# A change to a kernel

A Trainium2 kernel in Tile. Each change is traced through the code before it is run; then its result is given, and at the end why.

## The inputs

From the reference program:

~~~python
D_MODEL = 1024
BATCH = 1
SEQ = 1024
DEPTH = 1
HEAD_DIM = 64
ATTN_HEADS = 8
ATTN_W = ATTN_HEADS * HEAD_DIM
CONV_W = 256
MEM_HEADS = 4
MEM_W = MEM_HEADS * HEAD_DIM
MIX_W = ATTN_W + CONV_W + MEM_W
N_MEM = 256
DILATED_PATTERNS = ((128, 1), (512, 4), (2048, 16))
ROPE_THETA = 500000.0
ROT_DIM = HEAD_DIM // 4
CONV_K = 31
FFN_CONV_K = 3
D_FF = 2816
IN_COLS = 3 * ATTN_W + 2 * CONV_W + MEM_W
SPLITS = (ATTN_W, 2 * ATTN_W, 3 * ATTN_W, 3 * ATTN_W + 2 * CONV_W)
NORM_EPS = 1e-6
NEG_INF = -1e30
kernel_name = "hybrid_dilated_conformer_memory_block"
_drawn_inputs = setup_inputs
def setup_inputs(seed: int = 0) -> dict:
    key = jax.random.key(seed)
    ks = jax.random.split(key, 24)
    f32 = jnp.float32
    def nrm(k, shape, scale):
        return jax.random.normal(k, shape, f32) * scale
    def gain(k, shape):
        return 1.0 + 0.02 * jax.random.normal(k, shape, f32)
    offsets = jax.random.randint(ks[2], (BATCH, 1), 0, 1024, dtype=jnp.int32)
    positions = (jnp.arange(SEQ, dtype=jnp.int32)[None, :] + offsets).astype(jnp.int32)
    return {
        "x": nrm(ks[0], (BATCH, SEQ, D_MODEL), 1.0),
        "mem": nrm(ks[1], (BATCH, N_MEM, D_MODEL), 1.0),
        "positions": positions,
        "mix_norm_g": gain(ks[3], (DEPTH, D_MODEL)),
        "mem_norm_g": gain(ks[4], (DEPTH, D_MODEL)),
        "w_in": nrm(ks[5], (DEPTH, D_MODEL, IN_COLS), D_MODEL ** -0.5),
        "w_mem_kv": nrm(ks[6], (DEPTH, D_MODEL, 2 * MEM_W), D_MODEL ** -0.5),
        "q_norm_g": gain(ks[7], (DEPTH, HEAD_DIM)),
        "k_norm_g": gain(ks[8], (DEPTH, HEAD_DIM)),
        "mq_norm_g": gain(ks[9], (DEPTH, HEAD_DIM)),
        "mk_norm_g": gain(ks[10], (DEPTH, HEAD_DIM)),
        "conv_dw_w": nrm(ks[11], (DEPTH, CONV_K, CONV_W), CONV_K ** -0.5),
        "conv_dw_b": nrm(ks[12], (DEPTH, CONV_W), 0.02),
        "conv_ln_g": gain(ks[13], (DEPTH, CONV_W)),
        "conv_ln_b": nrm(ks[14], (DEPTH, CONV_W), 0.02),
        "w_out": nrm(ks[15], (DEPTH, MIX_W, D_MODEL), MIX_W ** -0.5),
        "ffn_norm_g": gain(ks[16], (DEPTH, D_MODEL)),
        "w_up": nrm(ks[17], (DEPTH, D_MODEL, 2 * D_FF), D_MODEL ** -0.5),
        "ffn_dw_w": nrm(ks[18], (DEPTH, FFN_CONV_K, 2 * D_FF), FFN_CONV_K ** -0.5),
        "ffn_dw_b": nrm(ks[19], (DEPTH, 2 * D_FF), 0.02),
        "w_down": nrm(ks[20], (DEPTH, D_FF, D_MODEL), D_FF ** -0.5),
    }
def setup_inputs(seed=0):
    import zlib
    import numpy as np
    out = dict(_drawn_inputs(seed))
    spreads = {}
    factors = {'mix_norm_g': 7.666,
     'mem_norm_g': 8.0,
     'q_norm_g': 8.0,
     'k_norm_g': 8.0,
     'mq_norm_g': 8.0,
     'mk_norm_g': 8.0,
     'conv_dw_b': 33.774,
     'conv_ln_g': 39.736,
     'conv_ln_b': 43.016,
     'ffn_norm_g': 14.155,
     'ffn_dw_b': 14.051}
    for name, (base, spread) in spreads.items():
        noise = np.random.default_rng([zlib.crc32(name.encode()), seed]).standard_normal(out[name].shape)
        drawn = base * np.exp(spread * noise) if base else spread * noise
        out[name] = __import__('jax').numpy.asarray(drawn.astype(out[name].dtype))
    for name, factor in factors.items():
        out[name] = (out[name] * factor).astype(out[name].dtype)
    return out
~~~

## The kernel

This version passes the check below. Parts that the changes do not touch are left out, as marked.

~~~python
from fractions import Fraction
from itertools import count as count_up
import numpy as np
import concourse.bass as bass
import concourse.tile as tile
from concourse import mybir
F = mybir.dt.float32
R = mybir.dt.float32r
I32 = mybir.dt.int32
AF = mybir.ActivationFunctionType
OP = mybir.AluOpType
AX = mybir.AxisListType.X
PSUM = bass.MemoryType.PSUM
DRAM = bass.MemoryType.DRAM
S, D = 1024, 1024
NT = S // 128
KT = D // 128
FF = 2816
NF = FF // 128
EPS = 1e-6
MAGIC = 12582912.0
BIG = 19
KINDS = (("early", 19), ("x", 3), ("conv", 5), ("qk", 6), ("prob", 12), ("v", 2), ("pt", 2), ("u", 1), ("mx_part", 2),
         ("q_m", 2))
KEPT = dict(qk=4, prob=4, v=2, pt=2, u=1, mx_part=2, conv=3)
ORDER = "q0 kv g0 g1 v0 q1 v1 q2 m q3".split()
HEAD0 = 2
PACE = (1, 2)
EARLY = 12
PRIOS = {"softmax_weights": 1000, "memory_values": -60, "memory_heads": 60, "add_out": 200}
ROUNDS = [[0], [4, 5], [1, 6], [7], [2], [3]]
def constants():
# ... lines 33 to 49 left out
        scale = Fraction(2) ** (2 + 12 * (i + 1))
        part = Fraction(int(rest * scale), 1) / scale
        parts.append(np.float32(float(part)))
        rest -= part
    row = np.tile(np.r_[inv, np.array(parts, np.float32)], (128, 1))
    c["small"] = np.concatenate([np.eye(128, dtype=np.float32), row], axis=1)
    return c
class Steps:
    def __init__(self, tc):
        self.tc = tc
        self.kinds, self.left, self.room, self.freed, self.work = {}, {}, {}, [], []
        self.kept, self.used = {}, {}
    def kind(self, name, pool, count, tag=None, bufs=None):
        self.kinds[name] = pool, tag or name, bufs or count
        self.left[name], self.used[name] = count, 0
        self.room.setdefault(tag or name, bufs or count)
    def take(self, name):
        pool, tag, bufs = self.kinds[name]
        meant = [n - self.used[other] for other, n in self.kept.items() if other != name and self.kinds[other][1] == tag]
        if not self.left[name] or self.room[tag] <= sum(n for n in meant if n > 0):
            return False
        self.use(name, 1)
        return True
    def use(self, name, n):
        self.left[name] -= n
        self.used[name] += n
        self.room[self.kinds[name][1]] -= n
    def new(self, name, shape, dtype=F):
        while not self.take(name):
            yield
        pool, tag, bufs = self.kinds[name]
        return pool.tile(shape, dtype, name=name, tag=tag, bufs=bufs)
    def several(self, n, name, shape, dtype=F):
        tiles = []
        for _ in range(n):
            tiles.append((yield from self.new(name, shape, dtype)))
        return tiles
    def free(self, *names):
        self.freed += names
    def start(self, *work):
        self.work += work
    def tick(self):
        for name in self.freed:
            self.use(name, -1)
        self.freed = []
        done = []
        for w in self.work[:]:
            with self.tc.high_priority(offset=PRIOS.get(w.__name__, 0)):
                if next(w, self) is self:
                    done.append(w)
        self.work = [w for w in self.work if w not in done]
def block(tc, a, out):
    nc = tc.nc
    pe, act, dve, pool, sp = nc.tensor, nc.scalar, nc.vector, nc.gpsimd, nc.sync
    def f32(ap):
        return ap.bitcast(F)
    def passes(n):
        return [(k, i, j) for k in n for i, j in ((0, 0), (0, 1), (1, 0))]
    def natural(t):
        return t.rearrange("p (q s r) -> p q r s", r=4, s=16)
    def classed(t):
        return t.rearrange("p (q r s) -> p q r s", r=4, s=16)
    cpool = tc.alloc_tile_pool(name="consts", bufs=1)
    dpool = tc.alloc_tile_pool(name="scratch", bufs=1, space=DRAM)
    small = cpool.tile([128, 141], F, name="small")
    ident, inv, tau = small[:, 0:128], small[:, 128:136], small[:, 136:141]
    sp.dma_start(small, a["c_small"])
    identr = cpool.tile([128, 128], R, name="identr")
    dve.tensor_copy(identr, ident)
    expo = cpool.tile([128, 4], F, name="expo")
    pool.memset(expo, -0.5)
    def rsqrt(dst, src, scale):
        pool.tensor_scalar(dst, src, scale, EPS, OP.mult, OP.add)
        pool.tensor_tensor(dst, dst, expo[:, : dst.shape[1]], OP.pow)
    qk_d = [dpool.tile([128, 4, S], F, name=f"qk_d{p}") for p in range(4)]
    v_d = [dpool.tile([S, 4, 128], F, name=f"v_d{c}") for c in range(2)]
    vr_d = [dpool.tile([4, 256, 4, 128], F, name=f"vr_d{c}") for c in range(2)]
    qm_d = dpool.tile([128, 4, S], F, name="qm_d")
    km_d = dpool.tile([128, 4, 256], F, name="km_d")
    vm_d = dpool.tile([256, 4, 128], F, name="vm_d")
    m_d = dpool.tile([128, 8, 2, S], F, name="m_d")
    stored = {}
    def count(key):
        stored[key] = stored.get(key, 0) + 1
    st = Steps(tc)
    psp = tc.alloc_tile_pool(name="psum", bufs=1, space=PSUM)
    for name, n in (("proj", 2), ("turn", 2), ("s", 2), ("o", 1), ("z", 1)):
        st.kind(name, psp, n)
    at = tc.alloc_tile_pool(name="attention", bufs=1, side="right")
# ... lines 139 to 142 left out
    masks = at.tile([128, 4, 256], F, name="masks")
    zero = at.tile([128, 1], F, name="zero")
    pool.memset(zero, 0.0)
    mixed, kind_of, keeping = {}, {}, []
    def room_for(k):
        if not keeping:
            return "mx_part"
        before = [j for ks in ROUNDS[: round_of[k]] for j in ks if j not in kind_of]
        for name in keeping:
            if st.left[name] - 2 * len(before) >= 2:
                return name
        return None
    round_of = {k: n for n, ks in enumerate(ROUNDS) for k in ks}
    def new_mixed(k):
        while not room_for(k):
            yield
        kind_of[k] = room_for(k)
        return (yield from st.several(2, kind_of[k], [128, S], R))
    def finish_mixed(k, parts):
        if kind_of[k] == "mx_part":
            for i, t in enumerate(parts):
                sp.dma_start(m_d[:, k, i], f32(t))
            st.free("mx_part", "mx_part")
            del kind_of[k]
            count(("mixed", k))
        else:
            mixed[k] = parts
    def scores(t, ps, mask, nm, den):
        dve.tensor_tensor_reduce(t, ps, mask, -0.125, 3.0e38, OP.add, OP.min, nm)
        act.activation(t, t, AF.Exp, bias=nm, scale=-1.0, accum_out=den)
    def scores_of(n, blocks):
        probs, waiting = [], []
        for u in range(0, n + 2, 2):
# ... lines 176 to 180 left out
            if u < n:
# ... lines 182 to 184 left out
                for i in range(2):
                    q, ks, mask, nm, den = blocks(u + i)
                    for j in range(2):
                        pe.matmul(ps[:, i], q, ks[j], start=(j == 0), stop=(j == 1))
                    waiting.append((prob[:, u % 4 + i], ps[:, i], mask, nm, den))
                    probs.append(prob[:, u % 4 + i])
                yield
# ... lines 192 to 208 left out
    def gather(ps, terms):
        n = len(terms)
        for i, (c0, c1, val, pr) in enumerate(terms):
            pe.matmul(ps[:, c0:c1], val, pr, start=(i == 0), stop=(i == n - 1))
    def split_mixed(k, parts, src, cut=slice(None)):
        hi, lo = (t[:, cut] for t in parts)
        act.activation(natural(hi), classed(src), AF.Copy)
        yield
        dve.tensor_tensor(natural(lo), classed(src), f32(natural(hi)), OP.subtract)
# ... lines 218 to 221 left out
        w, wd, rows = ww[:, 0:2], ww[:, 2:4], ww[0:8].rearrange("p a b -> p (a b)")
        w2 = yield from st.new("w2", [16, 8, 2, 4])
        wc = yield from st.new("wc", [128, 16])
        ps = yield from st.new("z", [128, 512])
# ... lines 226 to 255 left out
        ps = yield from st.new("z", [128, 512])
# ... lines 257 to 264 left out
        ps = yield from st.new("z", [128, 512])
# ... lines 266 to 379 left out
        n, adder = (2, dve) if h == 7 else (1, pool)
        cuts = [slice(S // n * i, S // n * (i + 1)) for i in range(n)]
        for cut in cuts:
# ... lines 383 to 409 left out
        for half in range(2):
# ... lines 411 to 413 left out
                def blocks(u):
                    c0 = 512 * half + 128 * u
                    return (qs[o][:, c0 : c0 + 128], [kms[o][:, i] for i in range(2)], zero.to_broadcast([128, 256]),
                            stat[:, 0, u : u + 1], stat[:, 1, u : u + 1])
# ... lines 418 to 433 left out
        ps = yield from st.new("o", [128, 512])
# ... lines 435 to 440 left out
        dst = pairs[to : to + 64]
# ... lines 442 to 453 left out
    wpool = tc.alloc_tile_pool(name="weights", bufs=1)
    for name, n in (("w_raw", 2), ("w_hi", 8), ("w_lo", 8)):
        st.kind(name, wpool, n)
    pw = tc.alloc_tile_pool(name="projections", bufs=1)
    with tc.tile_pool(name="p1", bufs=1, side="right") as p1:
# ... lines 459 to 461 left out
        hnT = [[pw.tile([128, 4, KT, 128], R, name=f"hnT{h}{i}") for i in range(2)] for h in range(2)]
        def by_row(src, name):
            t = yield from st.new("early", [128, D])
            sp.dma_start(t, bass.AP(tensor=src.tensor, offset=0, ap=[[0, 128], [1, D]]))
            return t
        class Chunk:
            def __init__(self, src, c0, n=1, step=256):
                self.src, self.c0, self.n, self.step, self.parts = src, c0, n, step, {}
        chunk_no = count_up()
# ... lines 471 to 529 left out
        ss = p1.tile([128, 16], F, name="ss")
        rs = p1.tile([128, 16], F, name="rs")
        def norm_rows(src, kind, g, col, parts, by_class):
            xn = yield from st.new("early", [128, D])
            act.activation(xn, src, AF.Square, accum_out=ss[:, col : col + 1])
# ... lines 535 to 540 left out
            for half in range(2):
# ... lines 542 to 548 left out
                yield
        def evacuate_rows(ps, col, hi, lo, by_class):
            if by_class:
                ps = ps.rearrange("p k (e s r) -> p (k e) r s", r=4, s=16)
                hi, lo = (t.rearrange("p k (e r s) -> p (k e) r s", r=4, s=16) for t in (hi, lo))
            act.activation(hi, ps, AF.Copy)
            dve.tensor_tensor(lo, ps, f32(hi), OP.subtract)
            st.free("s")
            count(("norm", col))
            yield
        memT = [[], []]
        xs = []
        def load_x(first, n):
            for b in range(first, first + n):
                t = yield from st.new("x", [128, D])
                sp.dma_start(t, a["x"][0, 128 * b : 128 * b + 128, :])
                xs.append(t)
# ... lines 566 to 595 left out
        rot_c = p1.tile([128, 8, 2, 16], F, name="rot_c")
        rot_s = p1.tile([128, 8, 2, 16], F, name="rot_s")
        gg = p1.tile([128, 2, 64], F, name="gg")
        room = at.tile([128, 1024], F, name="room", tag="big", bufs=BIG)
# ... lines 600 to 602 left out
        def rotary():
# ... lines 604 to 628 left out
            def fraction(t, w):
                for _ in range(2):
                    dve.tensor_scalar(w, t, MAGIC, MAGIC, OP.add, OP.subtract)
                    dve.tensor_tensor(t, t, w, OP.subtract)
                    yield
            for i, name in enumerate(("q_norm_g", "k_norm_g", "mq_norm_g", "mk_norm_g")):
                sp.dma_start(gains[:, i], bass.AP(tensor=a[name].tensor, offset=0, ap=[[0, 128], [1, 64]]))
            yield from fraction(turn, whole)
            dve.tensor_tensor(turn[:, 0:5], turn[:, 0:5], turn[:, 5:10], OP.add)
            dve.tensor_tensor(turn[:, 1:3], turn[:, 1:3], turn[:, 3:5], OP.add)
            dve.tensor_tensor(turn[:, 1], turn[:, 1], turn[:, 2], OP.add)
            dve.tensor_tensor(tot[:, 0], turn[:, 0], turn[:, 1], OP.add)
            dve.tensor_scalar(tot[:, 1], tot[:, 0], 1.0, 0.25, OP.mult, OP.add)
            yield from fraction(tot, whole[:, 0:2])
            dve.tensor_scalar(tot, tot, -0.5, 0.5, OP.max, OP.min)
            yield
            act.activation(sc, tot, AF.Sin, scale=6.2831845)
            yield
            sin, cos = (sc[:, i].rearrange("p (b f) -> p b f", f=8) for i in range(2))
            sin2 = whole.rearrange("p a b -> p (a b)")[:, 0:128].rearrange("p (b f) -> p b f", f=16)
            pool.tensor_scalar(sin2[:, :, 0:8], sin, 1.0, 0.0, OP.mult, OP.add)
            pool.tensor_scalar(sin2[:, :, 8:16], sin, -1.0, 0.0, OP.mult, OP.add)
            for i in range(2):
                for half in range(2):
                    cut = slice(8 * half, 8 * half + 8)
                    g = gains[:, i : i + 1, cut].to_broadcast([128, 8, 8])
                    dve.tensor_tensor(rot_c[:, :, i, cut], cos, g, OP.mult)
                    dve.tensor_tensor(rot_s[:, :, i, cut], sin2[:, :, cut], g, OP.mult)
            dve.tensor_tensor(gg, gains[:, 0:4:2], gains[:, 1:4:2], OP.mult)
            st.free("early", "early", "early")
            count("rotary")
        cwT = p1.tile([128, 2, 34], F, name="cwT")
        def small_constants():
# ... lines 662 to 670 left out
            for i in range(2):
                pe.transpose(ps[:, i, :34], cw[:, 128 * i : 128 * i + 128], ident[:34, :34])
            yield
            dve.tensor_copy(cwT, ps[:, :, :34])
            st.free("z", "early")
            count("constants")
        def heads(ps, g, keys, rot, dst, key):
            raw = yield from st.new("raw", [128, 4, 64])
            sq = yield from st.new("sq", [128, 4, 64])
            act.activation(raw.rearrange("p h d -> p (h d)"), ps[:, :256], AF.Copy)
            act.activation(sq, raw, AF.Square)
            st.free("proj")
            yield
            s4 = yield from st.new("s4", [128, 4])
            r4 = yield from st.new("r4", [128, 4])
            dve.tensor_reduce(s4, sq, AX, OP.add)
            st.free("sq")
            while not stored.get("rotary"):
                yield
            if keys is not None:
                n, d0 = 4 - keys, 16 if rot is not None else 0
                dve.tensor_tensor(raw[:, keys:, d0:], raw[:, keys:, d0:],
                                  gg[:, g : g + 1, d0:].to_broadcast([128, n, 64 - d0]), OP.mult)
            yield
            rsqrt(r4, s4, 1.0 / 64)
            st.free("s4")
            if rot is not None:
                t1 = yield from st.new("t1", [128, 4, 16])
                t2 = yield from st.new("t2", [128, 4, 16])
                pair = raw[:, :, 0:16].rearrange("p (i h) d -> p i h d", i=2)
                for t, table in ((t1, rot_c), (t2, rot_s)):
                    pool.tensor_tensor(t.rearrange("p (i h) d -> p i h d", i=2), pair,
                                       table[:, rot, :, None, :].to_broadcast([128, 2, 2, 16]), OP.mult)
                pool.tensor_tensor(raw[:, :, 0:8], t1[:, :, 0:8], t2[:, :, 8:16], OP.add)
                pool.tensor_tensor(raw[:, :, 8:16], t1[:, :, 8:16], t2[:, :, 0:8], OP.add)
                st.free("t1", "t2")
            yield
            dve.tensor_tensor(raw, raw, r4[:, :, None].to_broadcast([128, 4, 64]), OP.mult)
            st.free("r4")
            yield
            hl = yield from st.new("hl", [128, 4, 128], R)
            act.activation(hl[:, :, 0:64], raw, AF.Copy)
            yield
            dve.tensor_tensor(hl[:, :, 64:128], raw, f32(hl[:, :, 0:64]), OP.subtract)
            st.free("raw")
            yield
            pt = yield from st.new("turn", [128, 4, 128], R)
            for h in range(4):
                pe.transpose(pt[:, h], hl[:, h], identr)
            st.free("hl")
            yield
            t = yield from st.new("out", [128, 4, 128], R)
            act.activation(t, f32(pt), AF.Copy)
            st.free("turn", "out")
            sp.dma_start(dst, f32(t))
            count(key)
        def values(ps, dst, by_class, key):
            v = yield from st.new("out", [128, 4, 128], R)
            src = ps[:, :256].rearrange("p (h d) -> p h d", d=64)
            act.activation(v[:, :, 0:64], src, AF.Copy)
            yield
            dve.tensor_tensor(v[:, :, 64:128], src, f32(v[:, :, 0:64]), OP.subtract)
            st.free("proj", "out")
            sp.dma_start(dst, f32(v))
            for e, rows in enumerate(by_class):
                sp.dma_start(rows, f32(v[64 * e : 64 * e + 64]))
            count(key)
        def done_qk(p):
            return lambda t, ps: heads(ps, 0, 2, t, qk_d[p][:, :, 128 * t : 128 * t + 128], ("qk", p))
        def done_v(c):
            return lambda t, ps: values(ps, v_d[c][128 * t : 128 * t + 128],
                                        [vr_d[c][:, 32 * t + 16 * e : 32 * t + 16 * e + 16] for e in range(2)], ("v", c))
        def done_qm(t, ps):
            return heads(ps, 1, None, None, qm_d[:, :, 128 * t : 128 * t + 128], "qm")
        def done_km(t, ps):
            return heads(ps, 1, 0, None, km_d[:, :, 128 * t : 128 * t + 128], "km")
        def done_vm(t, ps):
            return values(ps, vm_d[128 * t : 128 * t + 128], [], "vm")
        def tile_times(lhs, key, t, c, done, last):
            while stored.get(("norm", key), 0) < 2:
                yield
            ps = yield from st.new("proj", [128, 512])
            for k, i, j in passes(range(KT)):
                while k not in c.parts:
                    yield
                pe.matmul(ps[:, :256], lhs[i][:, k], c.parts[k][j],
                          start=(k == 0 and i == 0 and j == 0), stop=(k == KT - 1 and i == 1))
                if k % 2 and i == 1 and last:
                    st.free("w_hi", "w_lo")
                if k == KT // 2 - 1 and i == 1:
                    yield
            st.start(done(t, ps))
            yield
        def rows_times(c, done):
            for t in range(NT):
                yield from tile_times([x[:, t % 4] for x in hnT[t // 4]], t, t, c, done, t == NT - 1)
        conv_in, conv = {}, {}
        def gated_units(i, c):
            conv_in[i] = yield from st.new("conv", [128, S])
            for half in range(2):
                pss = []
                for part in (1, 0):
                    ps = yield from st.new("proj", [128, 512])
                    pss.append(ps)
                    for k, u, v in passes(range(KT)):
                        while k not in c.parts:
                            yield
                        pe.matmul(ps, c.parts[k][u][:, 128 * part : 128 * part + 128],
                                  hnT[half][v][:, :, k],
                                  start=(k == 0 and u == 0 and v == 0), stop=(k == KT - 1 and u == 1))
                        if k % 2 and u == 1 and half and part == 0:
                            st.free("w_hi", "w_lo")
                        if k % 2 and u == 1 and k < KT - 1:
                            yield
                    if part:
                        sg = yield from st.new("out", [128, 512])
                        st.start(gate(ps, sg))
                    yield
                st.start(gated(i, half, pss, sg))
        def gate(ps, sg):
            act.activation(sg, ps, AF.Sigmoid)
            st.free("proj")
            yield
        def gated(i, half, pss, sg):
            dst = conv_in[i][:, 512 * half : 512 * half + 512]
            dve.tensor_tensor(natural(dst), classed(pss[1]), classed(sg), OP.mult)
            st.free("proj", "out")
            if half:
                st.start(conv_taps(i))
            yield
        def conv_taps(i):
            while not stored.get("constants") or i and not stored.get("conv"):
                yield
            acc = conv[i] = yield from st.new("conv", [128, S])
            for n, k in enumerate((15, *range(15), *range(16, 31))):
                w = cwT[:, i, k : k + 1]
                if n == 0:
                    dve.tensor_scalar(acc, conv_in[i], w, cwT[:, i, 31:32], OP.mult, OP.add)
                else:
                    c0, c1 = max(0, 15 - k), min(S, S + 15 - k)
                    dve.scalar_tensor_tensor(acc[:, c0:c1], conv_in[i][:, c0 + k - 15 : c1 + k - 15], w, acc[:, c0:c1],
                                             OP.mult, OP.add)
                for _ in range(PACE[i]):
                    yield
            st.free("conv")
            count("conv")
            if i:
                st.start(conv_norm(0, "z"), conv_norm(1, "turn"))
        def conv_norm(first, kind):
            for b in range(first, NT, 2):
                cut = slice(128 * b, 128 * b + 128)
                ps = yield from st.new(kind, [128, 256])
                for i in range(2):
                    pe.transpose(ps[:, 128 * i : 128 * i + 128], conv[i][:, cut], ident)
                yield
                st6 = yield from st.new("st6", [128, 6])
# ... lines 827 to 830 left out
                dve.bn_aggr(mv, st6)
                rsqrt(rv, mv[:, 1:2], 1.0)
                yield
                dve.tensor_scalar(xh, ps, mv[:, 0:1], rv, OP.subtract, OP.mult)
                st.free("st6", "mv", "rv")
                yield
                for i in range(2):
                    pe.transpose(ps[:, 128 * i : 128 * i + 128], xh[:, 128 * i : 128 * i + 128], ident)
                st.free("raw")
                yield
                for i in range(2):
                    act.activation(conv[i][:, cut], ps[:, 128 * i : 128 * i + 128], AF.Identity,
                                   scale=cwT[:, i, 32:33], bias=cwT[:, i, 33:34])
                st.free(kind)
                count("conv_norm")
            if first == 0:
                while stored["conv_norm"] < NT:
                    yield
                for i in range(2):
                    yield
                    act.activation(conv[i], conv[i], AF.Silu)
                    parts = yield from new_mixed(4 + i)
                    act.activation(parts[0], conv[i], AF.Copy)
                    yield
                    dve.tensor_tensor(parts[1], conv[i], f32(parts[0]), OP.subtract)
                    st.free("conv")
                    finish_mixed(4 + i, parts)
# ... lines 858 to 865 left out
        def memory_rows():
            st.start(memory_norms())
            for c, done in zip(kv, (done_km, done_vm)):
                for t in range(2):
                    yield from tile_times(memT[t], 8 + t, t, c, done, t == 1)
            for _ in range(4):
                st.free("early")
# ... lines 873 to 878 left out
        def projections():
            for n, name in enumerate(ORDER):
                if n == HEAD0:
                    st.kept = dict(KEPT)
                    st.start(head(0))
                yield from work[name][1]()
        chunks = [c for name in ORDER for c in work[name][0]]
        st.start(load_x(0, 1), load_chunks(chunks), norms(), load_x(1, 7))
        for _ in projections():
            st.tick()
        pw.release()
        xpool = tc.alloc_tile_pool(name="resid", bufs=1)
        x_sb = [xpool.tile([128, D], F, name=f"x{b}") for b in range(NT)]
        p2 = tc.alloc_tile_pool(name="p2", bufs=1)
        st.kind("mx", p2, 8)
        keeping.append("mx")
        st.kind("mx_more", at, 4, "big", BIG)
        keeping.append("mx_more")
        st.kept.update(mx_part=0)
        def load_mixed(k):
            while not stored.get(("mixed", k)):
                if kind_of.get(k, "mx_part") != "mx_part":
                    return
                yield
            parts = yield from new_mixed(k)
            for part in range(2):
                sp.dma_start(f32(parts[part]), m_d[:, k, part])
            mixed[k] = parts
        def out_projections():
            for ks in ROUNDS:
                for k in ks:
                    while k not in mixed or (k, 1) not in wo:
                        yield
                for t in range(NT):
                    for half in range(2):
                        ps = yield from st.new("proj", [128, 512])
                        for n, (k, i, j) in enumerate(passes(ks)):
                            pe.matmul(ps, mixed[k][i][:, 128 * t : 128 * t + 128], wo[k, half][j],
                                      start=(n == 0), stop=(n == 3 * len(ks) - 1))
                            if n % 6 == 5 and n < 3 * len(ks) - 1:
                                yield
                        st.start(add_out(ps, x_sb[t][:, 512 * half : 512 * half + 512]))
                        yield
                for k in ks:
                    st.free("w_hi", "w_lo", "w_hi", "w_lo", kind_of[k], kind_of[k])
        def add_out(ps, dst):
            dve.tensor_tensor(dst, ps, dst, OP.add)
            st.free("proj")
            yield
        def load_resid():
            for b in range(NT):
                sp.dma_start(x_sb[b], a["x"][0, 128 * b : 128 * b + 128, :])
                yield
        st.start(load_resid(), *(load_mixed(k) for k in range(6)))
        main = out_projections()
        while stored.get("qm", 0) < NT or stored.get("conv_parts", 0) < 2:
            next(main)
            st.tick()
    p2b = tc.alloc_tile_pool(name="p2b", bufs=1, side="right")
    for name, n in (("km", 2), ("vm", 4), ("pairs_m", 2), ("stat_m", 4)):
        st.kind(name, p2b, n)
    st.start(memory_heads(0))
    for _ in main:
        st.tick()
    st.tick()
    p2b.release()
    at.release()
    p2.release()
    with (
        tc.tile_pool(name="p3r", bufs=1, side="right") as p3r,
        tc.tile_pool(name="p3", bufs=1) as p3,
    ):
        g_ffn = p3r.tile([128, D], F, name="g_ffn", tag="y", bufs=4)
        sp.dma_start(g_ffn, bass.AP(tensor=a["ffn_norm_g"].tensor, offset=0, ap=[[0, 128], [1, D]]))
        fw = p3r.tile([2 * NF, 4, 128], F, name="fw", tag="y", bufs=4)
        sp.dma_start(fw[:, 0:3], a["ffn_dw_w"][0].rearrange("k (t p) -> t k p", p=128))
        sp.dma_start(fw[:, 3], a["ffn_dw_b"].rearrange("o (t p) -> (o t) p", p=128))
        fwT = p3r.tile([128, 4, 2 * NF], F, name="fwT")
        ps = psp.tile([128, 4, 128], F, name="ps_n", tag="turn", bufs=2)
        for i in range(4):
            pe.transpose(ps[:, i, : 2 * NF], fw[:, i], ident[: 2 * NF, : 2 * NF])
        dve.tensor_copy(fwT, ps[:, :, : 2 * NF])
        hT = [p3r.tile([128, NT, KT, 128], R, name=f"hT{i}") for i in range(2)]
        ss2 = p3r.tile([128, NT], F, name="ss2")
        for t in range(NT):
            xn = p3r.tile([128, D], F, name="xn2", tag="y", bufs=4)
            col = ss2[:, t : t + 1]
            act.activation(xn, x_sb[t], AF.Square, accum_out=col)
            rsqrt(col, col, 1.0 / D)
            dve.scalar_tensor_tensor(xn, x_sb[t], col, g_ffn, OP.mult, OP.mult)
            for half in range(2):
                ps = psp.tile([128, 4, 128], F, name="ps_n", tag="turn", bufs=2)
                for k in range(4):
                    c0 = 128 * (4 * half + k)
                    pe.transpose(ps[:, k], xn[:, c0 : c0 + 128], ident)
                hi, lo = (hT[i][:, t, 4 * half : 4 * half + 4] for i in range(2))
                act.activation(hi, ps, AF.Copy)
                dve.tensor_tensor(lo, ps, f32(hi), OP.subtract)
        def order_up(ct):
            if ct in (0, NF):
                return [(half, *x) for half in range(2) for x in passes(range(KT))]
            return [(half, *x) for x in passes(range(KT)) for half in range(2)]
        def up(ct):
            w = {}
            for g in range(0, KT, 4):
                raw = wpool.tile([128, 4, 128], F, name="up_raw", tag="w_raw", bufs=2)
                sp.dma_start(raw, a["w_up"][0][128 * g : 128 * g + 512, 128 * ct : 128 * ct + 128]
                             .rearrange("(k p) c -> p k c", p=128))
                hi = wpool.tile([128, 4, 128], R, name="up_hi", tag="w_hi", bufs=8)
                lo = wpool.tile([128, 4, 128], R, name="up_lo", tag="w_lo", bufs=8)
                act.activation(hi, raw, AF.Copy)
                pool.tensor_tensor(lo, raw, f32(hi), OP.subtract)
                for k in range(4):
                    w[g + k] = hi[:, k], lo[:, k]
            pss = [psp.tile([128, 512], F, name="ps_up", tag=tag, bufs=n) for tag, n in (("s", 2), ("o" if ct < NF else "z", 1))]
            for half, k, i, j in order_up(ct):
                pe.matmul(pss[half], w[k][i], hT[j][:, 4 * half : 4 * half + 4, k],
                          start=(k == 0 and i == 0 and j == 0), stop=(k == KT - 1 and i == 1))
            y = p3r.tile([128, S], F, name="y", tag="y", bufs=4)
            tap3, b = [fwT[:, i, ct : ct + 1] for i in range(3)], fwT[:, 3, ct : ct + 1]
            edge = p3r.tile([128, 1], F, name="edge", tag="edge", bufs=4)
            for half, ps in enumerate(pss):
                c0, c1 = 512 * half, 512 * half + 512
                act.activation(y[:, c0:c1], ps, AF.Identity, scale=tap3[1], bias=b)
                dve.scalar_tensor_tensor(y[:, c0 + 1 : c1], ps[:, 0:511], tap3[0], y[:, c0 + 1 : c1], OP.mult, OP.add)
                if half:
                    dve.scalar_tensor_tensor(y[:, c0 : c0 + 1], edge, tap3[0], y[:, c0 : c0 + 1], OP.mult, OP.add)
                else:
                    dve.tensor_copy(edge, ps[:, 511:512])
                dve.scalar_tensor_tensor(y[:, c0 - half : c1 - 1], ps[:, 1 - half :], tap3[2], y[:, c0 - half : c1 - 1],
                                         OP.mult, OP.add)
            return y
        def gated(ct):
            fg = up(ct)
            act.activation(fg, fg, AF.Silu)
            fu = up(NF + ct)
            dve.tensor_tensor(fg, fg, fu, OP.mult)
            hi, lo = (p3.tile([128, S], R, name=nm, tag=nm, bufs=4) for nm in ("g_hi", "g_lo"))
            act.activation(hi, fg, AF.Copy)
            dve.tensor_tensor(lo, fg, f32(hi), OP.subtract)
            return hi, lo
        def down_weights(ct):
            w = [p3.tile([128, D], R, name=nm, tag=nm, bufs=3) for nm in ("dn_hi", "dn_lo")]
            for half in range(2):
                cut = slice(512 * half, 512 * half + 512)
                raw = wpool.tile([128, 512], F, name="dn_raw", tag="w_raw", bufs=2)
                sp.dma_start(raw, a["w_down"][0, 128 * ct : 128 * ct + 128, cut])
                act.activation(w[0][:, cut], raw, AF.Copy)
                pool.tensor_tensor(w[1][:, cut], raw, f32(w[0][:, cut]), OP.subtract)
            return w
        def down(gs, cts, last):
            ws = [down_weights(ct) for ct in cts]
            for t in range(NT):
                for half in range(2):
                    ps = psp.tile([128, 512], F, name="ps_dn", tag="proj", bufs=2)
                    for n, (k, i, j) in enumerate(passes(range(len(cts)))):
                        pe.matmul(ps, gs[k][i][:, 128 * t : 128 * t + 128], ws[k][j][:, 512 * half : 512 * half + 512],
                                  start=(n == 0), stop=(n == 3 * len(cts) - 1))
                    dst = x_sb[t][:, 512 * half : 512 * half + 512]
                    dve.tensor_tensor(dst, ps, dst, OP.add)
                if last:
                    sp.dma_start(out[128 * t : 128 * t + 128, :], x_sb[t])
        before = None
        for c in range(NF // 2):
            cts = [2 * c, 2 * c + 1]
            gs = [gated(ct) for ct in cts]
            if before:
                down(*before, False)
            before = (gs, cts)
        down(*before, True)
    xpool.release()
    wpool.release()
    psp.release()
    dpool.release()
    cpool.release()
def kernel(**inputs):
    import concourse.bacc as bacc
    from concourse.bass_utils import run_bass_kernel_spmd
    arrays = {name: np.ascontiguousarray(x) for name, x in inputs.items()}
    arrays.update({"c_" + name: np.ascontiguousarray(x) for name, x in constants().items()})
    nc = bacc.Bacc("TRN2", target_bir_lowering=False, num_devices=1)
    aps = {
        name: nc.dram_tensor(name, x.shape, mybir.dt.from_np(x.dtype), kind="ExternalInput").ap()
        for name, x in arrays.items()
    }
    out = nc.dram_tensor("out", (S, D), F, kind="ExternalOutput").ap()
    with tile.TileContext(nc, schedule_with_timeline_sim=True) as tc:
        block(tc, aps, out)
    r = run_bass_kernel_spmd(nc, [arrays], core_ids=[0])
    return r.results[0]["out"].reshape(1, S, D)
~~~

## The check

Each version is built for the chip and then run in the instruction-level simulator with its race detector on. The run must end, and the outputs must be finite and agree with the reference within bounds. A version can fail by a data race, a semaphore race, a deadlock, NaN or inf, wrong values, a read of memory that it has not written, or a refusal by the build. The simulator fills memory that was never written with NaN and refuses most reads of bytes that still belong to an earlier tile. Tile gives a tile its slot at its first write; tiles of one tag take their slots in the order in which the code first writes them, while other ready work may be reordered; a deadlock over slots is found when the kernel is built.

## Change 1, to the kernel above

~~~diff
--- before.py
+++ after.py
@@ -944,9 +944,10 @@
     p2b.release()
     at.release()
     p2.release()
+    h_d = [dpool.tile([128, D], F, name=f"h_d{t}") for t in range(NT)]
+    g_d = [dpool.tile([128, S], F, name=f"g_d{ct}") for ct in range(NF)]
     with (
         tc.tile_pool(name="p3r", bufs=1, side="right") as p3r,
-        tc.tile_pool(name="p3", bufs=1) as p3,
     ):
         g_ffn = p3r.tile([128, D], F, name="g_ffn", tag="y", bufs=4)
         sp.dma_start(g_ffn, bass.AP(tensor=a["ffn_norm_g"].tensor, offset=0, ap=[[0, 128], [1, D]]))
@@ -958,95 +959,148 @@
         for i in range(4):
             pe.transpose(ps[:, i, : 2 * NF], fw[:, i], ident[: 2 * NF, : 2 * NF])
         dve.tensor_copy(fwT, ps[:, :, : 2 * NF])
-        hT = [p3r.tile([128, NT, KT, 128], R, name=f"hT{i}") for i in range(2)]
+        HT = S // 2
+        KH = KT // 2
+        ops = {nm: [p3r.tile([128, KH, HT], R, name=f"{nm}{i}") for i in range(2)]
+               for nm in ("A11", "A12", "A22", "S1", "S2", "S3", "S4")}
         ss2 = p3r.tile([128, NT], F, name="ss2")
+        def turn_rows(rows, nm, t):
+            ps = psp.tile([128, KH, 128], F, name="ps_n", tag="turn", bufs=2)
+            for k in range(KH):
+                pe.transpose(ps[:, k], rows[:, 128 * k : 128 * k + 128], ident)
+            hi, lo = (x[:, :, 128 * t : 128 * t + 128] for x in ops[nm])
+            act.activation(hi, ps, AF.Copy)
+            dve.tensor_tensor(lo, ps, f32(hi), OP.subtract)
+        xns = {}
+        def norm(t):
+            sp.dma_start(h_d[t], x_sb[t])
+            sq = p3r.tile([128, D], F, name="sq2", tag="y", bufs=4)
+            col = ss2[:, t : t + 1]
+            act.activation(sq, x_sb[t], AF.Square, accum_out=col)
+            rsqrt(col, col, 1.0 / D)
+            xns[t] = x_sb[t]
+            dve.scalar_tensor_tensor(x_sb[t], x_sb[t], col, g_ffn, OP.mult, OP.mult)
         for t in range(NT):
-            xn = p3r.tile([128, D], F, name="xn2", tag="y", bufs=4)
-            col = ss2[:, t : t + 1]
-            act.activation(xn, x_sb[t], AF.Square, accum_out=col)
-            rsqrt(col, col, 1.0 / D)
-            dve.scalar_tensor_tensor(xn, x_sb[t], col, g_ffn, OP.mult, OP.mult)
-            for half in range(2):
-                ps = psp.tile([128, 4, 128], F, name="ps_n", tag="turn", bufs=2)
-                for k in range(4):
-                    c0 = 128 * (4 * half + k)
-                    pe.transpose(ps[:, k], xn[:, c0 : c0 + 128], ident)
-                hi, lo = (hT[i][:, t, 4 * half : 4 * half + 4] for i in range(2))
-                act.activation(hi, ps, AF.Copy)
-                dve.tensor_tensor(lo, ps, f32(hi), OP.subtract)
-        def order_up(ct):
-            if ct in (0, NF):
-                return [(half, *x) for half in range(2) for x in passes(range(KT))]
-            return [(half, *x) for x in passes(range(KT)) for half in range(2)]
-        def up(ct):
+            norm(t)
+            if t < 4:
+                turn_rows(xns[t][:, 0:512], "A11", t)
+                turn_rows(xns[t][:, 512:1024], "A12", t)
+        for t in range(4):
+            lowr, high = xns[t], xns[t + 4]
+            s1, s2, s3, s4 = (p3r.tile([128, 512], F, name=f"s{i}", tag="sum", bufs=6) for i in range(4))
+            dve.tensor_tensor(s3, lowr[:, 0:512], high[:, 0:512], OP.subtract)
+            turn_rows(s3, "S3", t)
+            dve.tensor_tensor(s1, high[:, 0:512], high[:, 512:1024], OP.add)
+            turn_rows(s1, "S1", t)
+            dve.tensor_tensor(s2, s1, lowr[:, 0:512], OP.subtract)
+            turn_rows(s2, "S2", t)
+            dve.tensor_tensor(s4, lowr[:, 512:1024], s2, OP.subtract)
+            turn_rows(s4, "S4", t)
+            turn_rows(high[:, 512:1024], "A22", t)
+        xpool.release()
+        pu = tc.alloc_tile_pool(name="pu", bufs=1)
+        BANKS = {"a": ("s", 2), "b": ("proj", 2), "c": ("turn", 2)}
+        def split(src, shape, adder):
+            hi = wpool.tile(shape, R, name="up_hi", tag="w_hi", bufs=8)
+            lo = wpool.tile(shape, R, name="up_lo", tag="w_lo", bufs=8)
+            act.activation(hi, src, AF.Copy)
+            adder.tensor_tensor(lo, src, f32(hi), OP.subtract)
+            return hi, lo
+        def up_weights(ct):
+            def load(half, col):
+                t = p3r.tile([128, KH, 128], F, name="up_raw", tag="raw", bufs=5)
+                sp.dma_start(t, a["w_up"][0][512 * half : 512 * half + 512, 128 * col : 128 * col + 128]
+                             .rearrange("(k p) c -> p k c", p=128))
+                return t
+            def comb(x, y):
+                t = p3r.tile([128, KH, 128], F, name="up_sum", tag="wsum", bufs=4)
+                dve.tensor_tensor(t, x, y, OP.subtract)
+                return t
             w = {}
-            for g in range(0, KT, 4):
-                raw = wpool.tile([128, 4, 128], F, name="up_raw", tag="w_raw", bufs=2)
-                sp.dma_start(raw, a["w_up"][0][128 * g : 128 * g + 512, 128 * ct : 128 * ct + 128]
-                             .rearrange("(k p) c -> p k c", p=128))
-                hi = wpool.tile([128, 4, 128], R, name="up_hi", tag="w_hi", bufs=8)
-                lo = wpool.tile([128, 4, 128], R, name="up_lo", tag="w_lo", bufs=8)
-                act.activation(hi, raw, AF.Copy)
-                pool.tensor_tensor(lo, raw, f32(hi), OP.subtract)
-                for k in range(4):
-                    w[g + k] = hi[:, k], lo[:, k]
-            pss = [psp.tile([128, 512], F, name="ps_up", tag=tag, bufs=n) for tag, n in (("s", 2), ("o" if ct < NF else "z", 1))]
-            for half, k, i, j in order_up(ct):
-                pe.matmul(pss[half], w[k][i], hT[j][:, 4 * half : 4 * half + 4, k],
-                          start=(k == 0 and i == 0 and j == 0), stop=(k == KT - 1 and i == 1))
-            y = p3r.tile([128, S], F, name="y", tag="y", bufs=4)
-            tap3, b = [fwT[:, i, ct : ct + 1] for i in range(3)], fwT[:, 3, ct : ct + 1]
-            edge = p3r.tile([128, 1], F, name="edge", tag="edge", bufs=4)
-            for half, ps in enumerate(pss):
-                c0, c1 = 512 * half, 512 * half + 512
-                act.activation(y[:, c0:c1], ps, AF.Identity, scale=tap3[1], bias=b)
-                dve.scalar_tensor_tensor(y[:, c0 + 1 : c1], ps[:, 0:511], tap3[0], y[:, c0 + 1 : c1], OP.mult, OP.add)
-                if half:
-                    dve.scalar_tensor_tensor(y[:, c0 : c0 + 1], edge, tap3[0], y[:, c0 : c0 + 1], OP.mult, OP.add)
-                else:
-                    dve.tensor_copy(edge, ps[:, 511:512])
-                dve.scalar_tensor_tensor(y[:, c0 - half : c1 - 1], ps[:, 1 - half :], tap3[2], y[:, c0 - half : c1 - 1],
-                                         OP.mult, OP.add)
-            return y
+            b11, b12 = load(0, ct), load(0, NF + ct)
+            shape = [128, KH, 128]
+            w["B11"] = split(b11, shape, pool)
+            t1 = comb(b12, b11)
+            b22 = load(1, NF + ct)
+            t3 = comb(b22, b12)
+            t2 = comb(b22, t1)
+            b21 = load(1, ct)
+            w["B21"] = split(b21, shape, pool)
+            w["T3"] = split(t3, shape, pool)
+            w["T1"] = split(t1, shape, pool)
+            t4 = comb(b21, t2)
+            w["T2"] = split(t2, shape, pool)
+            w["B22"] = split(b22, shape, pool)
+            w["T4"] = split(t4, shape, pool)
+            return w
+        def product(ps, x, w, first, last):
+            for n, (k, i, j) in enumerate(passes(range(KH))):
+                pe.matmul(ps, w[i][:, k], ops[x][j][:, k], start=(first and n == 0), stop=(last and n == 3 * KH - 1))
+        def bank(which, ct):
+            if which == "d":
+                return psp.tile([128, 512], F, name="ps_d", tag="oz"[ct % 2], bufs=1)
+            tag, n = BANKS[which]
+            return psp.tile([128, 512], F, name="ps_" + which, tag=tag, bufs=n)
         def gated(ct):
-            fg = up(ct)
+            w = up_weights(ct)
+            cg, cu = (pu.tile([128, S], F, name=nm, tag="c", bufs=3) for nm in ("cg", "cu"))
+            p1, p5, u2, v = (pu.tile([128, 512], F, name=nm, tag="part", bufs=5) for nm in ("p1", "p5", "u2", "v"))
+            pa = bank("a", ct)
+            product(pa, "A11", w["B11"], True, False)
+            act.activation(p1, pa, AF.Copy)
+            pd = bank("d", ct)
+            product(pd, "S3", w["T3"], True, False)
+            product(pa, "A12", w["B21"], False, True)
+            act.activation(cg[:, 0:512], pa, AF.Copy)
+            pc = bank("c", ct)
+            product(pc, "S1", w["T1"], True, False)
+            act.activation(p5, pc, AF.Copy)
+            pb = bank("b", ct)
+            product(pb, "S2", w["T2"], True, True)
+            dve.tensor_tensor(u2, pb, p1, OP.add)
+            pool.tensor_tensor(v, u2, p5, OP.add)
+            dve.tensor_tensor(cu[:, 512:1024], pd, v, OP.add)
+            product(pc, "S4", w["B22"], False, True)
+            dve.tensor_tensor(cu[:, 0:512], pc, u2, OP.add)
+            product(pd, "A22", w["T4"], False, True)
+            dve.tensor_tensor(cg[:, 512:1024], pd, u2, OP.add)
+            ys = []
+            for c, col in ((cu, NF + ct), (cg, ct)):
+                y = p3r.tile([128, S], F, name="y", tag="y", bufs=4)
+                tap, b = [fwT[:, i, col : col + 1] for i in range(3)], fwT[:, 3, col : col + 1]
+                act.activation(y, c, AF.Identity, scale=tap[1], bias=b)
+                dve.scalar_tensor_tensor(y[:, 1:S], c[:, 0 : S - 1], tap[0], y[:, 1:S], OP.mult, OP.add)
+                dve.scalar_tensor_tensor(y[:, 0 : S - 1], c[:, 1:S], tap[2], y[:, 0 : S - 1], OP.mult, OP.add)
+                ys.append(y)
+            fu, fg = ys
             act.activation(fg, fg, AF.Silu)
-            fu = up(NF + ct)
             dve.tensor_tensor(fg, fg, fu, OP.mult)
-            hi, lo = (p3.tile([128, S], R, name=nm, tag=nm, bufs=4) for nm in ("g_hi", "g_lo"))
-            act.activation(hi, fg, AF.Copy)
-            dve.tensor_tensor(lo, fg, f32(hi), OP.subtract)
-            return hi, lo
-        def down_weights(ct):
-            w = [p3.tile([128, D], R, name=nm, tag=nm, bufs=3) for nm in ("dn_hi", "dn_lo")]
-            for half in range(2):
-                cut = slice(512 * half, 512 * half + 512)
-                raw = wpool.tile([128, 512], F, name="dn_raw", tag="w_raw", bufs=2)
-                sp.dma_start(raw, a["w_down"][0, 128 * ct : 128 * ct + 128, cut])
-                act.activation(w[0][:, cut], raw, AF.Copy)
-                pool.tensor_tensor(w[1][:, cut], raw, f32(w[0][:, cut]), OP.subtract)
-            return w
-        def down(gs, cts, last):
-            ws = [down_weights(ct) for ct in cts]
-            for t in range(NT):
-                for half in range(2):
-                    ps = psp.tile([128, 512], F, name="ps_dn", tag="proj", bufs=2)
-                    for n, (k, i, j) in enumerate(passes(range(len(cts)))):
-                        pe.matmul(ps, gs[k][i][:, 128 * t : 128 * t + 128], ws[k][j][:, 512 * half : 512 * half + 512],
-                                  start=(n == 0), stop=(n == 3 * len(cts) - 1))
-                    dst = x_sb[t][:, 512 * half : 512 * half + 512]
-                    dve.tensor_tensor(dst, ps, dst, OP.add)
-                if last:
-                    sp.dma_start(out[128 * t : 128 * t + 128, :], x_sb[t])
-        before = None
-        for c in range(NF // 2):
-            cts = [2 * c, 2 * c + 1]
-            gs = [gated(ct) for ct in cts]
-            if before:
-                down(*before, False)
-            before = (gs, cts)
-        down(*before, True)
-    xpool.release()
+            sp.dma_start(g_d[ct], fg)
+        for ct in range(NF):
+            gated(ct)
+        DBANKS = [("s", 2), ("s", 2), ("proj", 2), ("proj", 2), ("turn", 2), ("turn", 2), ("o", 1), ("z", 1)]
+        def half_raw(src):
+            t = p3r.tile([128, 512], F, name="dn_raw", tag="raw", bufs=5)
+            sp.dma_start(t, src)
+            return t
+        for part in range(2):
+            banks = [psp.tile([128, 512], F, name="ps_dn", tag=tag, bufs=n) for tag, n in DBANKS]
+            for k in range(NF):
+                gk = split(half_raw(g_d[k][:, HT * part : HT * part + HT]), [128, 512], dve)
+                wk = [split(half_raw(a["w_down"][0, 128 * k : 128 * k + 128, 512 * half : 512 * half + 512]), [128, 512], pool)
+                      for half in range(2)]
+                for n, ps in enumerate(banks):
+                    t, half = n // 2, n % 2
+                    for m, (i, j) in enumerate(((0, 0), (0, 1), (1, 0))):
+                        pe.matmul(ps, gk[i][:, 128 * t : 128 * t + 128], wk[half][j],
+                                  start=(k == 0 and m == 0), stop=(k == NF - 1 and m == 2))
+            for n, ps in enumerate(banks):
+                t, half = 4 * part + n // 2, n % 2
+                r = pu.tile([128, 512], F, name="res", tag="part", bufs=5)
+                sp.dma_start(r, h_d[t][:, 512 * half : 512 * half + 512])
+                dve.tensor_tensor(r, ps, r, OP.add)
+                sp.dma_start(out[128 * t : 128 * t + 128, 512 * half : 512 * half + 512], r)
+        pu.release()
     wpool.release()
     psp.release()
     dpool.release()
~~~

### Trace

1. Hunks in order.
 - `h_d` (8 tiles) and `g_d` (22 tiles) join `dpool`; `p3` goes.
 - `hT` becomes 14 `ops` tiles `[128, 4, 512]` in `p3r`; new tag `sum` (6).
 - `norm` stores `x_sb[t]` to `h_d[t]`, then normalises it in place; `turn_rows` uses PSUM `turn`.
 - `xpool.release()` moves inside the `with`; `pu` opens with tags `c` (3) and `part` (5).
 - `up_weights` uses `raw` (5), `wsum` (4), `w_hi`/`w_lo` (8). `gated` uses PSUM `s`, `proj`, `turn`, `o`/`z` and stores to `g_d`.
 - The down projection holds 8 banks at once and writes `out` through `res` tiles.

2. Is the seven-product algebra right? With A split by tokens and features, `s3 = A11 - A21`, `s1 = A21 + A22`, `s2 = s1 - A11`, `s4 = A12 - s2`. The weights are `t1 = b12 - b11`, `t3 = b22 - b12`, `t2 = b22 - t1`, `t4 = b21 - t2`.
 - `cg[:, 0:512]` = A11·B11 + A12·B21 = C11.
 - `u2` = P1 + S2·T2. `cu[:, 512:]` = S3·T3 + u2 + S1·T1 = C22.
 - `cu[:, 0:512]` = S1·T1 + S4·B22 + u2 = C12.
 - `cg[:, 512:]` = S3·T3 + A22·T4 + u2 = C21; the sign is carried by `t4`, reversed from the usual form. Columns `ct` and `NF + ct` match gate and up. The values agree.

3. Are product shapes legal? `w[i][:, k]` is [128, 128], `ops[x][j][:, k]` is [128, 512], and `ps` is [128, 512] fp32 = 2048 B, one bank. `passes(range(4))` gives 12 matmuls; `n == 0` starts and `n == 11` stops. Legal.

4. Does reading a bank in mid-group break anything? `act.activation(p1, pa, AF.Copy)` reads after 12 of 24 matmuls, and the second product has `first=False`, so it accumulates. The Trainium skill's PSUM page allows a synchronised mid-group read, and no second group has `start` in that bank meanwhile: a, b, c and d lie in separate tags. Tile puts the later matmul behind the read of the same tile. `pd` and `pc` follow the same pattern, so every partial sum survives.

5. PSUM count: `s` 2, `proj` 2, `turn` 2, `o` 1, `z` 1 = 8 banks, unchanged. In the down part `DBANKS` names each bank once; with part=1 the same tags reuse slots after the `res` additions. First writes run n = 0..7 at k = 0. No cycle.

6. Slot cycles in SBUF? A trip takes 7 pairs of `w_hi`/`w_lo` out of 8: B11, B21, T3, T1, T2, B22, T4. Trip 1's B11 takes the eighth, and its B21 waits for trip 0's B11 product, which needs only B11 and `A11`. `raw` holds 4 of 5, `wsum` 3 of 4, `part` 4 of 5, `c` 2 of 3, `y` 2 of 4. In the down loop, 3 pairs and 3 raws per k. Every wait points to earlier work.

7. Are the first reads fed? `xns[t]` is `x_sb[t]`, written by the residual additions and then by `norm`. The h_d store precedes the in-place write and Tile orders that write behind it. The `sq` tile is only a destination. `g_d[k]` is stored by `gated(k)` before its load, and `h_d[t]` likewise; all 1024 columns of `y` come from `act.activation(y, c, ...)`. `fu, fg = ys` matches the order (cu, cg). The local `p1` shadows an outer pool only inside `gated`.

8. Engines: `pool.tensor_tensor(v, u2, p5)` has SBUF operands, as do the pool splits; additions from PSUM go to `dve` with one PSUM input each. All legal.

9. Syntax and stack: a parenthesised `with` holding one item and a trailing comma is accepted. `xpool` is the top of the left side once `p2` is released, so `pu` can take its place; `p3r` is on the right. `pu` is released before `wpool`. The order holds.

10. Does SBUF hold it? Per partition:
 - `cpool`: 564 + 512 + 16 = 1,092 B.
 - `wpool`: (2 + 8 + 8) × 2048 = 36,864 B, with `w_raw` at the 2048 B that the old phase-3 tiles show.
 - `p3r`: `ops` 14 × 8192 = 114,688; `y` 4 × 4096 = 16,384; `sum` 6 × 2048 = 12,288; `raw` 5 × 2048 = 10,240; `wsum` 4 × 2048 = 8,192; `fwT` 704; `ss2` 32. Sum 162,528 B.
 - `pu`: 3 × 4096 + 5 × 2048 = 22,528 B.
 With `xpool` gone: 1,092 + 36,864 + 162,528 + 22,528 = 223,012 B = 217.8 KiB. The Trainium skill's SBUF page gives about 208 KiB usable (212,992 B) after the descriptor scratch. The excess is about 10,020 B, before padding.

11. Can the earlier stage be smaller? While `xpool` (8 × 4096 = 32,768 B) lives, a whole `p3r` gives 1,092 + 36,864 + 32,768 + 162,528 = 233,252 B, above even the active 229,376 B. Counting only the tags already in use (no `raw`, no `wsum`): 233,252 − 18,432 = 214,820 B, still above 212,992.

12. Cross-check with the version that passes: `hT` 65,536 + `y` 16,384 + 736 + small `edge` slots, `p3` 8 × 4096 + 6 × 4096 = 57,344, `xpool` 32,768, `wpool` 36,864, `cpool` 1,092 = about 210,724 B, 205.8 KiB. That lies just under 208 KiB and agrees with the limit. The new tags have no printed line that lets `sum` share space with `raw` or `pu` with `p3r`: different tags in a pool hold separate slots until the pool is released.

13. Weighing: algebra, banks, slots and first writes hold. The space total exceeds the usable SBUF both before and after the `xpool` release, and this is met when the build places the pools, ahead of any run. The remaining doubt is whether the allocator's real limit or its placing of unused tags is more generous. The forecast is a build refusal for lack of space.

Verdict before the run: the build refuses it (chance of passing: 17 in 100).

### Result

The version was refused by the build.

~~~text
ValueError: Not enough space for pool "p3r" with 158.71875 kb per partition, max_allocated=0 in MemoryType.SB. There was 138.75 kb per partition left
  Pool allocated at kernel.py:950
  line 1120, in kernel: block(tc, aps, out)
  line 1107, in block: cpool.release()
~~~

## Trying a fix

Steps 10 and 11 found this: step 10's 162,528 B for `p3r` is the message's 158.71875 kb; with `xpool` live, 138.75 kb remains. A repair must cut 19.97 kb there, yet keep `p3r` plus `pu` within 170.75 kb after `xpool.release()`.

~~~diff
--- before.py
+++ after.py
@@ -988,5 +988,5 @@
         for t in range(4):
             lowr, high = xns[t], xns[t + 4]
-            s1, s2, s3, s4 = (p3r.tile([128, 512], F, name=f"s{i}", tag="sum", bufs=6) for i in range(4))
+            s1, s2, s3, s4 = (p3r.tile([128, 512], F, name=f"s{i}", tag="wsum", bufs=4) for i in range(4))
             dve.tensor_tensor(s3, lowr[:, 0:512], high[:, 0:512], OP.subtract)
             turn_rows(s3, "S3", t)
@@ -1009,5 +1009,5 @@
         def up_weights(ct):
             def load(half, col):
-                t = p3r.tile([128, KH, 128], F, name="up_raw", tag="raw", bufs=5)
+                t = pu.tile([128, KH, 128], F, name="up_raw", tag="raw", bufs=5)
                 sp.dma_start(t, a["w_up"][0][512 * half : 512 * half + 512, 128 * col : 128 * col + 128]
                              .rearrange("(k p) c -> p k c", p=128))
@@ -1081,5 +1081,5 @@
         DBANKS = [("s", 2), ("s", 2), ("proj", 2), ("proj", 2), ("turn", 2), ("turn", 2), ("o", 1), ("z", 1)]
         def half_raw(src):
-            t = p3r.tile([128, 512], F, name="dn_raw", tag="raw", bufs=5)
+            t = pu.tile([128, 512], F, name="dn_raw", tag="raw", bufs=5)
             sp.dma_start(t, src)
             return t
~~~

Sharing `wsum` removes 12 kb and moving `raw` removes 10 kb, so `p3r` needs 136.71875 of 138.75 kb. `pu` grows to 32 kb, with about 34.03 kb left after `xpool.release()`. Four slots hold one token block's four sums, and later weight sums reuse them once the transposes are done. `raw` is first used after `pu` opens. The remaining risk is a fault hidden behind the refusal, such as the mid-group PSUM reads or slot order. Chance of passing: 77 in 100.

The patched version stopped with an error in the simulator.

~~~text
RuntimeError: Attempt to read from psum tensor ps_a_7613 but that data is in the middle of an accumulation group. 
~~~

### A second try, on top of the first

The space fault is gone, and the refusal had hidden a second one. `ps_a` is the bank `pa`: `product(pa, "A11", w["B11"], True, False)` starts a group without a stop, and `act.activation(p1, pa, AF.Copy)` reads it before the second product stops it. Step 4 let this through by the chip's rule, but the simulator refuses it. The same slip stands on `pc`, read into `p5`, and on `pd`, read into `cu[:, 512:1024]`. One part of the repair is to stop each group before its read. Giving the second product its own start as well needs no accumulation beyond a stop, but loses the first product from the bank, so it must be added from SBUF: `p1` for `pa`, `v` in place of `u2` for `pc`, and `u2 + pd` for `pd`.

~~~diff
--- before.py
+++ after.py
@@ -1047,12 +1047,12 @@
             p1, p5, u2, v = (pu.tile([128, 512], F, name=nm, tag="part", bufs=5) for nm in ("p1", "p5", "u2", "v"))
             pa = bank("a", ct)
-            product(pa, "A11", w["B11"], True, False)
+            product(pa, "A11", w["B11"], True, True)
             act.activation(p1, pa, AF.Copy)
             pd = bank("d", ct)
-            product(pd, "S3", w["T3"], True, False)
-            product(pa, "A12", w["B21"], False, True)
-            act.activation(cg[:, 0:512], pa, AF.Copy)
+            product(pd, "S3", w["T3"], True, True)
+            product(pa, "A12", w["B21"], True, True)
+            dve.tensor_tensor(cg[:, 0:512], pa, p1, OP.add)
             pc = bank("c", ct)
-            product(pc, "S1", w["T1"], True, False)
+            product(pc, "S1", w["T1"], True, True)
             act.activation(p5, pc, AF.Copy)
             pb = bank("b", ct)
@@ -1061,7 +1061,8 @@
             pool.tensor_tensor(v, u2, p5, OP.add)
             dve.tensor_tensor(cu[:, 512:1024], pd, v, OP.add)
-            product(pc, "S4", w["B22"], False, True)
-            dve.tensor_tensor(cu[:, 0:512], pc, u2, OP.add)
-            product(pd, "A22", w["T4"], False, True)
+            dve.tensor_tensor(u2, pd, u2, OP.add)
+            product(pc, "S4", w["B22"], True, True)
+            dve.tensor_tensor(cu[:, 0:512], pc, v, OP.add)
+            product(pd, "A22", w["T4"], True, True)
             dve.tensor_tensor(cg[:, 512:1024], pd, u2, OP.add)
             ys = []
~~~

Every group now runs from start to stop before a read, and Tile holds each second start behind the readers of the same tile. The four sums stay C11, C12, C21 and C22; `u2` changes in place only after `v` has read it. No tile is added, so the space totals and the four `part` slots stand. Rounding moves slightly. What remains is the tolerance of the seven-product form and any slot or race fault later in the run. Chance of passing: 83 in 100.

The patched version passed the check.

The run confirms both repairs together in the simulator; it was not run on a chip. Three stopped reads satisfy the check. The first try cures the space fault, since its build reached the simulator. The second keeps the seven products, but it gives up adding the second product inside `pa`, `pc` and `pd`: `cg[:, 0:512]` now needs a DVE addition instead of an ACT copy, and `u2` takes one DVE addition more. Whether a stop alone would have sufficed was not tried.

## Why change 1 failed

A pool's whole size, tags first used later included, must fit beside every pool alive when it is placed; the build's message gives this rule. Before the change `p3r` and `p3` together took about 140,000 B beside `xpool`, small `edge` slots aside, and so they fitted. The later `xpool.release()` helps `pu`, not the placing of `p3r`.

The second rule comes from the simulator: it refuses a read of PSUM data that is in the middle of an accumulation group. The Trainium skill's PSUM page allows a synchronised read of a partial sum in the middle of a group, so this part is the check's demand. In the old third stage each bank got `stop` on its last matmul before any engine read it, which protected `up` and `down`. With a start and a stop on every product, each bank holds one finished product at each read, and the additions elsewhere supply the rest.

On a chip. The build refuses this version, so no program exists and nothing reaches a chip.

The trace in hindsight. The forecast of a build refusal was right, and step 11 decided it: 233,252 B with `xpool` alive exceeds 212,992 by 20,260, against 20,448 in the message. Step 10's total after the release is correct as a sum, but the build stopped earlier, at `p3r`. Step 6 is false in "`wsum` 3 of 4": `t1`, `t3`, `t2` and `t4` take four of four. The result settles the doubt in step 13 about the real limit and about unused tags: all count. Step 4 gives the chip's rule but missed that the simulator refuses the read, so step 13's "banks" do not hold for the check. The patched version passes with the stopped groups and keeps the four sums of step 2.

To carry over. When a change adds tags to a pool opened before another pool is released, add up all its tags in bytes, including those first used after the release, beside every pool still alive. To pass this simulator, see also that each PSUM group is stopped before it is read; the chip allows a synchronised read in mid-group.
